# A change to a kernel

A Trainium2 kernel in raw Bass. Each change is traced through the code before it is run; then its result is given, and at the end why.

## The inputs

From the reference program:

~~~python
D_MODEL = 1024
BATCH = 1
SEQ = 256
DEPTH = 1
CTX_LEN = 256
GRID_W = 64
A_CHUNK = 2 * GRID_W
A_WIDTH = D_MODEL
A_GROUPS = 8
A_GROUP_DIM = A_WIDTH // A_GROUPS
GLA_HEADS = 4
GLA_DK = D_MODEL // 2
GLA_DV = D_MODEL
GLA_HEAD_K = GLA_DK // GLA_HEADS
GLA_HEAD_V = GLA_DV // GLA_HEADS
GLA_GATE_RANK = 16
GLA_TAU = 16.0
GLA_CHUNK = 64
N_EXPERTS = 16
N_EXPERT_GROUPS = 4
EXPERTS_PER_GROUP = N_EXPERTS // N_EXPERT_GROUPS
TOP_K = 2
D_EXPERT = 3 * D_MODEL // 2
MOE_BLOCK = 128
EPS = 1e-6
IN_SIZES = (2 * A_WIDTH, GLA_DK, GLA_DK, GLA_DV, GLA_DV, GLA_GATE_RANK, GLA_GATE_RANK, 2 * D_MODEL)
IN_COLS = sum(IN_SIZES)
DEPTH_2 = 2
CHUNK = 64
DN_HEADS = 8
DN_DK = 128
DN_DV = 128
DN_WIDTH = DN_HEADS * DN_DK
CONV_K = 4
SA_HEADS = 8
SA_HD = 128
SA_WIDTH = SA_HEADS * SA_HD
IDX_HEADS = 8
IDX_HD = 64
TOPK_MAX = 256
Q_BLOCK = 128
XA_HEADS = 4
XA_HD = 256
XA_WIDTH = XA_HEADS * XA_HD
N_MEM = 256
ROPE_THETA = 500000.0
ROPE_DIV = 4
N_BRANCH = 3
NORM_EPS = 1e-6
def setup_inputs(seed=0):
    out = dict(first_inputs(seed))
    for name, value in second_inputs(seed + 1).items():
        if name != "x":
            out[name + "_2"] = value
    return out
def setup_inputs(seed=0):
    import zlib
    import numpy as np
    out = dict(_drawn_inputs(seed))
    spreads = {}
    factors = {'g_norm1': 2.859,
     'b_gate2': 3.742,
     'gla_norm_g': 5.618,
     'sgu_ln_g': 8.0,
     'sgu_ln_b': 5.76,
     'sgu_b': 6.18,
     'b_branch': 8.0,
     'norm_mem_2': 8.0,
     'dn_norm_2': 13.623,
     'norm_final_2': 8.02,
     'g_norm2': 3.353,
     'b_router': 2.779,
     'norm_ffn_2': 5.645}
    for name, (base, spread) in spreads.items():
        noise = np.random.default_rng([zlib.crc32(name.encode()), seed]).standard_normal(out[name].shape)
        drawn = base * np.exp(spread * noise) if base else spread * noise
        out[name] = __import__('jax').numpy.asarray(drawn.astype(out[name].dtype))
    for name, factor in factors.items():
        out[name] = (out[name] * factor).astype(out[name].dtype)
    return out
~~~

## The kernel

This version passes the check below. Parts that the changes do not touch are left out, as marked.

~~~python
import numpy as np
import concourse.bass as bass
from concourse import mybir
from contextlib import ExitStack
F32 = mybir.dt.float32
F32R = mybir.dt.float32r
I32 = mybir.dt.int32
AF = mybir.ActivationFunctionType
OP = mybir.AluOpType
AX = mybir.AxisListType
ACT_SETS = [{AF.Exp, AF.Tanh}, {AF.Tanh, AF.Sigmoid}, {AF.Tanh, AF.Silu, AF.Sin}, {AF.Tanh, AF.Gelu_apprx_tanh}, {AF.Ln}, {AF.Sqrt}]
ANY_SET = {AF.Copy, AF.Identity, AF.Square, AF.Abs, AF.Relu}
T = 256
KT = 8
# ... lines 15 to 24 left out
def constants():
    p, f = np.meshgrid(np.arange(128), np.arange(128), indexing="ij")
    m = {"one": p >= 0, "eye": p == f, "le": p <= f, "ge": p >= f, "lt": p < f, "gt": p > f}
    small = np.zeros((128, 128), np.float32)
# ... lines 29 to 37 left out
        self.sem, self.count, self.used, self.at = sem, count, False, 0
def flat(waits):
    for w in waits:
        if isinstance(w, Tok):
            yield w
        elif w is not None:
            yield from flat(w)
def latest(waits):
    return max((w.at for w in flat([waits])), default=0)
class Stream:
    def __init__(self, sem):
        self.sem, self.q, self.at = sem, [], 0
    def do(self, fn, *waits, tok=None, ns=100):
        t, ws = tok or Tok(), list(flat(waits))
# ... lines 52 to 54 left out
        t.at = self.at = max(self.at, latest(ws) + 60) + ns
# ... lines 56 to 59 left out
        for _, _, t in self.q:
# ... lines 61 to 75 left out
        self.t, self.free = t, []
class Part:
    def __init__(self, hi, lo):
        self.hi, self.lo, self.tok = hi, lo, {}
# ... lines 80 to 85 left out
class Lane:
    def __init__(self, *parts):
        self.parts, self.pending = list(parts), None
    def step(self):
        while self.parts:
            self.pending = next(self.parts[0], "end")
            if self.pending != "end":
                return
            self.parts.pop(0)
    def due(self):
        if callable(self.pending):
            return 0 if self.pending() else None
        return latest(self.pending)
class Program:
    NB = 6
    SLOT = 4096
    def __init__(self, nc, A, ctx):
        self.nc, self.A, self.ctx = nc, A, ctx
# ... lines 104 to 106 left out
        ctx.enter_context(nc.sbuf_tensor("arena", [128, 53200], F32))
        self.banks = [Bank(ctx.enter_context(nc.psum_tensor(f"bank{i}", [128, 512], F32))) for i in range(8)]
# ... lines 109 to 111 left out
        self.small = self.at("small", 3584, [512])
# ... lines 113 to 117 left out
        self.ONE, self.EYE = self.mask["one"], self.mask["eye"]
        self.sm = self.cst[:, 128 * len(MASKS):128 * len(MASKS) + 128]
        self.EPS = self.sm[:, 0:1]
# ... lines 121 to 123 left out
        self.lanes = []
    def sem(self, n):
        return self.ctx.enter_context(self.nc.semaphore(n))
    def at(self, name, off, shape, dt=F32):
        return self.nc.alloc_sbuf_tensor_at(name, [128] + shape, dt, offset=BASE + 4 * off)
    def col(self, n, i=0, k=1):
        return self.pf[:, COL[n] + i:COL[n] + i + k]
    def mm(self, out, l, r, start, stop, *w):
        k = 1 if l.dtype == F32R else 4
        return self.pe.do(lambda e: e.matmul(out, l, r, start=start, stop=stop, skip_group_check=True), *w,
                          ns=max(k * r.free_size(), (k + 1) // 2 * l.free_size()) / 2.4)
# ... lines 135 to 137 left out
    def af(self, out, i, func, *w, bias=0.0, scale=1.0, accum=None):
        ns = 93 * (1 + (not isinstance(scale, float)) + (not isinstance(bias, float))) + 0.83 * i.free_size()
        if func not in ANY_SET:
            if not any(func in s for s in self.sets):
                self.sets, ns = [s for s in ACT_SETS if func in s], ns + 1283
            self.sets = [s for s in self.sets if func in s]
        return self.act.do(lambda e: e.activation(out, i, func, bias=bias, scale=scale, accum_out=accum), *w, ns=ns)
    def acp(self, out, i, *w):
        return self.act.do(lambda e: e.copy(out, i), *w, ns=80 + 0.83 * i.free_size())
    def tt(self, out, a, b, op, *w, on=None):
        s = on or self.dve
        return s.do(lambda e: e.tensor_tensor(out, a, b, op), *w, ns=70 + 1.04 * out.free_size() * (1 if s is self.dve else 2))
    def ts(self, out, a, s1, s2, o1, o2, *w, on=None):
        s = on or self.dve
        if s2 is None:
            return s.do(lambda e: e.tensor_scalar(out, a, s1, None, o1), *w, ns=130 + 0.8 * out.free_size())
        return s.do(lambda e: e.tensor_scalar(out, a, s1, s2, o1, o2), *w, ns=130 + 0.8 * out.free_size())
    def stt(self, out, a, s, b, o1, o2, *w, rev1=False):
        return self.dve.do(lambda e: e.scalar_tensor_tensor(
            out=out, in0=a, scalar=s, in1=b, op0=o1, op1=o2, reverse1=rev1), *w, ns=130 + 1.04 * out.free_size())
    def cp(self, out, i, *w, on=None):
        return (on or self.dve).do(lambda e: e.tensor_copy(out, i), *w, ns=70 + 0.52 * out.free_size())
    def rcp(self, out, i, *w):
        return self.dve.do(lambda e: e.reciprocal(out, i), *w, ns=70 + 6.3 * out.free_size())
# ... lines 162 to 167 left out
    def dma(self, q, out, src, sem, count, *w):
        t = q.do(lambda e: e.dma_start(out, src).then_inc(sem, 16), *w, tok=Tok(sem, count), ns=60)
        t.at = self.bus = max(self.bus, t.at + 1500) + out.free_size() * out.shape[0] * 4 / 360
        return t
    def load(self, out, src, *w, q=None):
        self.nload += 1
        return self.dma(q or self.sp, out, src, self.sem(f"load{self.nload}"), 16, *w)
    def add_slot(self, i, off, *free):
        s = Slot(self.at(f"slot{i}", off, [self.SLOT]), self.at(f"slot{i}r", off, [self.SLOT], F32R), self.sem(f"ring{i}"), i)
        self.idle.append((s, list(flat(free))))
        self.pump()
    def pump(self):
        while self.want_ and self.idle:
# ... lines 181 to 186 left out
            for view, src in parts:
                s.n += 16
                t = self.dma(self.sp, view(s.t), src, s.sem, s.n, free)
# ... lines 190 to 193 left out
    def release(self, key, *read):
        s, _ = self.held.pop(key)
# ... lines 196 to 212 left out
        part.tok[k] = [th, tl]
    def bank(self):
# ... lines 215 to 218 left out
    def call(self, fn):
        self.todo.append(("call", fn))
# ... lines 221 to 225 left out
    def step(self):
        for t in self.todo:
# ... lines 228 to 233 left out
            s, ld = self.held[t[1]]
# ... lines 235 to 239 left out
        elif t[0] == "plain":
            s, ld = self.held[t[1]]
# ... lines 242 to 247 left out
    def unit(self, key, c0, n, xs, tm, evac, last, view=None):
        st = {}
        def part(h):
            def f(q):
# ... lines 252 to 254 left out
                for j, (xp, bk) in enumerate(zip(xs, st["b"])):
                    first = h == 0
                    for g in range(2 if tm else n // 128):
                        gs = slice(128 * g, 128 * g + 128)
                        for k in range(4):
                            kk = 4 * h + k
                            for w, v, wt in ((q.hi, xp.hi, q.th), (q.hi, xp.lo, q.th), (q.lo, xp.hi, q.tl)):
# ... lines 262 to 264 left out
                                first = False
# ... lines 266 to 275 left out
    def units(self, key, w, c0, xs, tm, evac):
        self.mixed((key, w, c0, xs, tm, evac))
    def mixed(self, *loads, load=True):
        for key, w, c0, *_ in loads if load else ():
            self.want(key, [self.block(w, c0)])
        for u in range(2):
            for key, w, c0, xs, tm, evac in loads:
                self.unit(key, 256 * u, 256, xs, tm, lambda xp, b, c, t, c0=c0, evac=evac: evac(xp, b, c0 + c, t), u == 1)
    def side_step(self, now=None):
        self.lanes = [l for l in self.lanes if l.parts]
# ... lines 286 to 289 left out
    def run(self, ratio=1):
        while self.todo:
            self.step()
            for _ in range(ratio):
                self.side_step(self.pe.at)
    @staticmethod
    def need(done, *keys):
        ready = lambda: all(k in done for k in keys)
        if not ready():
            yield ready
# ... lines 300 to 318 left out
def bc(a, n, axis):
    a = a.unsqueeze(axis)
    s = list(a.shape)
    s[axis] = n
    return a.to_broadcast(s)
def phase_a(P):
    A, Z = P.A, P.Z
    mm, tp, af, acp, tt, ts, stt, cp, rcp, fill = P.mm, P.tp, P.af, P.acp, P.tt, P.ts, P.stt, P.cp, P.rcp, P.fill
    col, sm, ONE, EYE, EPS, x = P.col, P.sm, P.ONE, P.EYE, P.EPS, P.x
    LE, GE = P.mask["le"], P.mask["ge"]
    B = P.banks
# ... lines 330 to 336 left out
    hx = Part(hx_hi, new("hx_lo", [KT, T], F32R)[0])
    hc_hi, HC = new("hc_hi", [KT, T], F32R)
    hc = Part(hc_hi, new("hc_lo", [KT, T], F32R)[0])
    ctx, CX = new("ctx", [KT, T])
    kx, QK = new("kx", [4, T])
    qx = new("qx", [4, T])[0]
    vx = new("vx", [2, 1024])[0]
    kc, KC = new("kc", [4, T])
    vc, VC = new("vc", [2, 1024])
    la, LA = new("la", [2, 4, T])
# ... lines 347 to 352 left out
    sguw, SGUW = new("sguw", [8, 128])
    sgub = new("sgub", [8, 128])[0]
    lr, LR = new("lr", [2, T])
    cs, _ = new("cs", [KT, 32])
    md0, MD = new("md0", [16, 32])
    md1, md2 = P.at("md1", MD, [16, 32]), None
    lnr = P.at("lnr", HC, [2, 1024])
    gt_tmp = HC + 2048
    gates = P.at("gates", HC, [16, T])
    bb = P.at("bb", CX, [2, 4, T])
# ... lines 363 to 366 left out
    ob = Part(P.at("ob_hi", LA, [KT, T], F32R), P.at("ob_lo", VC, [KT, T], F32R))
    m = P.at("m", LC, [KT, T])
    mp = Part(P.at("m_hi", QK, [KT, T], F32R), P.at("m_lo", LC, [KT, T], F32R))
    mod = P.small[:, 0:64]
    sqx = P.at("sqx", UU, [KT, T])
    sqc = P.at("sqc", ZV, [KT, T])
# ... lines 373 to 379 stand in the diff
    stage1 = [P.at(f"stage1{i}", WLR + 512 * i, [512]) for i in range(2)]
    l_pf = P.load(P.pf[:], A["cols"])
    l_cst = P.load(P.cst[:], A["cst"])
    l_mem = P.load(mem[:], A["memT"])
    w_mod = lambda g, i: [(lambda t: t[:, 0:4096].rearrange("p (k n) -> p k n", k=2),
                           A["w_mod"][256 * i:256 * i + 256, 2048 * g:2048 * g + 2048].rearrange("(k p) n -> p k n", p=128))]
    kv = lambda l, i: (("kv", l, i), A["w_mem_kv"][l], 512 * i, [(mem0, mem1)[l]], i >= 2, ev_kv(l))
    kv_load = lambda i, zone: P.want(("kv", 0, i), [P.block(A["w_mem_kv"][0], 512 * i)], zone)
    kv_load(0, 3)
    kv_load(1, 3)
    for i in range(3):
# ... lines 391 to 396 stand in the diff
    P.want(("mod", 0, 1), w_mod(0, 1), 30)
    f_lr = fill(wlr[:], 0.0, on=P.pool)
    f_g2 = fill(wg2[0:64, :], 0.0, on=P.pool)
# ... lines 400 to 406 stand in the diff
    c0 = af(cs[:, :, 0], col("c", 0, 8), AF.Silu, l_pf, f_cs)
    c1 = af(cs[:, :, 1], col("c_ctx", 0, 8), AF.Silu, l_pf, f_cs)
    bank_mod = B[3]
    def mod_part(g, i):
        def f(s, ld):
            t = None
            w = s[:, 0:4096].rearrange("p (k t j n) -> p k t j n", k=2, t=16, j=4)
            for k in range(2):
                for j in range(4):
                    t = mm(bank_mod.t[32 * j:32 * j + 32, :].rearrange("p (t n) -> p t n", t=16),
                           cs[:, 2 * i + k, :], w[:, k, :, j, :], i == 0 and k == 0, i == 3 and k == 1,
                           ld, c1, c0, bank_mod.free if i == 0 else None)
            mods[g] = t
            return t
        return f
    mods, modcol = {}, {}
    def mod_done(g, md, *w):
        t = P.dve.do(lambda e: e.transpose(md[:].rearrange("p t n -> p (t n)"), bank_mod.t[:, :]), mods[g], *w)
        bank_mod.free = [t]
        return t
    def rstd(src, sq, out, bank, ld):
        t = af(sq[:], src, AF.Square, ld)
        for k in range(KT):
            t2 = mm(bank.t[:, 0:T], ONE, sq[:, k, :], k == 0, k == KT - 1, t, l_cst, bank.free)
        t = af(out, bank.t[:, 0:T], AF.Sqrt, t2, bias=EPS, scale=1.0 / 1024)
        bank.free = [t]
        return rcp(out, out, t)
    def staggered(part, src, scaled, *w):
        th = {}
        for k in range(KT + 1):
            if k < KT:
                t = scaled(k)
                th[k] = [t, acp(part.hi[:, k, :], src[:, k, :], t, *w)]
            if k:
# ... lines 441 to 446 stand in the diff
    def ev_kv(l):
        def f(xp, b, c, t):
            n, j = nst[0] // 2 + 1, c // 256
# ... lines 450 to 495 stand in the diff
        j = (c - 2560) // 128
        done["k", xp is hx, j // 2] = r = acp(pa((kx if xp is hx else kc)[:, j:j + 2, :]), b[:], t, done["start"])
        return r
    def ev_v(xp, b, c, t):
        c -= 3072
        done["v", xp is hx, c // 256] = r = cp((vx if xp is hx else vc)[:, :, c:c + 256],
                                              b[:].rearrange("p (a n) -> p a n", a=2), t, done["start"])
        return r
    def ev_q(xp, b, c, t):
        j = (c - 2048) // 128
        done["q", j // 2] = r = af(pa(qx[:, j:j + 2, :]), b[:], AF.Copy, t, done["start"], scale=128 ** -0.5)
# ... lines 507 to 511 left out
    def ev_u(xp, b, c, t):
        done["u", c // 256] = r = af(pa(u[:, c // 128:c // 128 + 2, :]), b[:], AF.Gelu_apprx_tanh, t, done["gla"])
        return r
    def ev_r(xp, b, c, t):
        j = (c - 4096) // 128
        done["r", j // 2] = r = af(pa(rr[:, j:j + 2, :]), b[:], AF.Silu, t, done["gla"])
        return r
    def ev_g(xp, b, c, t):
        j = (c - 5152) // 128
        for a in range(2):
            r = af(gates[:, j + a, :], b[:, 256 * a:256 * a + 256], AF.Sigmoid, t, done["ln"], done["gla"],
                   bias=col("b_branch", j + a))
        done["g", j // 2] = r
        return r
    need = lambda *ks: P.need(done, *ks)
    def lr_part(q):
        t = None
        for r, (xp, bk) in enumerate(((hx, P.bank()), (hc, P.bank()))):
            for k in range(KT):
# ... lines 531 to 537 stand in the diff
    gl = P.at("gl", UU, [8, T])
    S16 = 1.0 / 16
    def decays(r, dst, w):
        for d in range(2):
            tmp = gtmp[:, d]
            ta, tn = [], []
            for g in range(2):
                bk = B[4 + 2 * d + g]
                for a in range(2):
                    h = 2 * g + a
                    t = mm(bk.t[:, 256 * a:256 * a + 256], wg2[32 * d:32 * d + 32, 128 * h:128 * h + 128],
                           lr[32 * d:32 * d + 32, r, :], a == 0, a == 1, done["lr", r], l_g2, bk.free if a == 0 else None)
                for a in range(2):
                    h = 2 * g + a
                    src = bk.t[:, 256 * a:256 * a + 256]
                    ta.append(af(tmp[:, h, :], src, AF.Abs, t, w, bias=col("b_gate2", 4 * d + h)))
                for a in range(2):
                    h = 2 * g + a
                    src = bk.t[:, 256 * a:256 * a + 256]
                    tn.append(ts(dst[:, d, h, :], src, col("b_gate2", 4 * d + h), 0.0, OP.add, OP.min, ta[-1], w))
                bk.free = [tn[-1]]
            t = af(tmp, tmp, AF.Exp, ta, scale=-1.0)
            t = af(tmp, tmp, AF.Ln, t, bias=ONE[:, 0:1])
            done["la", r, d] = tt(dst[:, d], dst[:, d], tmp, OP.subtract, t, tn)
            yield done["la", r, d]
            w = [w, done["la", r, d]]
    def ctx_state(d, h, i):
        e, kt = gl[:, 2 * i, :], gl[:, 2 * i + 1, :].rearrange("p (a n) -> p a n", a=2)
        L = lc[:, d, h, :]
        w = done["la", 1, d]
        t = P.dve.do(lambda s: s.tensor_tensor_scan(e, L, L, 0.0, OP.add, OP.bypass), w, gfree[i])
        if d == 0:
            t = ts(P.small[:, 64 + i:65 + i], e[:, T - 1:T], S16, None, OP.mult, None, t, gfree[i])
            t = af(e, e, AF.Exp, t, bias=P.small[:, 64 + i:65 + i], scale=-S16)
        else:
            t = tt(e, e, L, OP.subtract, t)
            t = af(e, e, AF.Exp, t, scale=S16)
        t = tt(e, e, kc[:, h, :], OP.mult, t, done["k", False, h // 2])
        bk = B[4 + i % 4]
        yield t, bk.free
        for a in range(2):
            t2 = tp(bk.t[:, 128 * a:128 * a + 128], e[:, 128 * a:128 * a + 128], t, bk.free, l_cst)
        t = acp(kt, bk.t[:, 0:256].rearrange("p (a n) -> p a n", a=2), t2, gfree[i])
        yield t
        for a in range(2):
            t2 = mm(bk.t[:, 256:512], kt[:, a, :], vc[:, a, 256 * h:256 * h + 256], a == 0, a == 1, t, bk.free,
                    done["v", False, h])
# ... lines 585 to 596 stand in the diff
        tq, tk, ti, tst = [], [], [], []
        for d in range(2):
            for c in range(2):
                b = bb[:, d, h, 128 * c:128 * c + 128]
                cc = slice(128 * c, 128 * c + 128)
                nm, pm = (sc_mid[i][:, d, h, c:c + 1] for i in range(2))
                tq.append(af(qm[d][:, cc], b, AF.Exp, done["bb"], fr, bias=nm, scale=S16))
                tk.append(af(km[d][:, cc], b, AF.Exp, done["bb"], fr, bias=pm, scale=-S16))
            ti.append(af(qi[d], bb[:, d, h, :], AF.Exp, done["bb"], fr, scale=S16))
            tst.append(af(kst[d], bb[:, d, h, 128 * d:128 * d + 128], AF.Exp, done["bb"], fr,
                          bias=sc_tot[:, d, h, d:d + 1], scale=-S16))
        wk, wq = done["k", True, h // 2], done["q", h // 2]
        mq, mk, mi, ms = [], [], [], []
        for d in range(2):
# ... lines 611 to 613 left out
            mi.append(tt(qi[d], qi[d], q, OP.mult, ti, wq))
        b4, b5, b6, b7 = B[4], B[5], B[6], B[7]
        yield mq, mk, ms, b4.free, b5.free
        for d in range(2):
            for c in range(2):
                cc = slice(128 * c, 128 * c + 128)
                t = mm(b4.t[:, 256 * d + 128 * c:256 * d + 128 * c + 128], km[d][:, cc], qm[d][:, cc], d == 0 and c == 0,
                       d == 1 and c == 1, mq[d], mk[d], b4.free)
        for d in range(2):
            t2 = tp(b5.t[:, 128 * d:128 * d + 128], kst[d], ms[d], b5.free)
        t_kt = acp(gl[:, 6, :], b5.t[:, 0:256], t2)
        t1 = tt(c2(att), b4.t[:, 0:256].rearrange("p (c n) -> p c n", c=2), bc(LE, 2, 1), OP.mult, t, fr)
        t3 = tt(c2(km[0]), b4.t[:, 256:512].rearrange("p (c n) -> p c n", c=2), bc(GE, 2, 1), OP.mult, t)
        t_att = tt(att, att, km[0], OP.add, t1, t3)
        b4.free = [t1, t3]
        yield t_kt, t_att, mi
        for d in range(2):
            t = mm(b5.t[:, 256:512] if d == 0 else b6.t[:, 0:256], kst[d], vx[:, d, 256 * h:256 * h + 256], True, True,
                   t_kt, b6.free, done["v", True, h])
            S1 = km[1] if d == 0 else qm[1]
            t = stt(S1, lc[:, d, h, :], sc_dec[:, d, h, d:d + 1], b5.t[:, 256:512] if d == 0 else b6.t[:, 0:256],
# ... lines 635 to 657 stand in the diff
            t_s = af(sq[j], b7.t[:, 256 * j:256 * j + 256], AF.Square, t)
        b7.free = [t_s]
        yield t_s
        for j in range(2):
            t = mm(b4.t[:, 0:T], ONE, sq[j], j == 0, j == 1, t_s, b4.free)
        rs = qi[0]
        t = af(rs, b4.t[:, 0:T], AF.Sqrt, t, bias=EPS, scale=1.0 / 256)
        b4.free = [t]
        t = rcp(rs, rs, t)
# ... lines 667 to 673 stand in the diff
    def gla():
        yield from need(("lr", 1), ("lr", 0))
        yield from decays(1, lc, [done["start"], hc.tok[KT - 1]])
        yield from decays(0, la, [done["start"], hc.tok[KT - 1]])
        done["decay"] = [done["la", r, d] for r in range(2) for d in range(2)]
        t = None
        tb = []
        for d in range(2):
            for h in range(4):
                for c in range(2):
# ... lines 684 to 690 stand in the diff
                        t = stt(bb[:, d, h, cc], bb[:, d, h, cc], P.small[:, 192 + 2 * h + c:193 + 2 * h + c], L,
                                OP.subtract, OP.subtract, t, rev1=True)
                    tb.append(t)
        yield tb
        b5 = bb[:].rearrange("p d h (c n) -> p d h c n", c=2)
        for d in range(2):
            mid, end = (63, 127) if d == 0 else (64, 0)
            ts(sc_mid[0][:, d], b5[:, d, :, :, mid], -S16, None, OP.mult, None, tb)
            ts(sc_mid[1][:, d], b5[:, d, :, :, mid], S16, None, OP.mult, None, tb)
# ... lines 700 to 721 stand in the diff
                P.split_x(ob, 2 * h + j, o[:, h, j, :], t, done["gla"])
            yield
    def sgu_side():
        yield from need("lnr", *[("zv", i) for i in range(4)])
        yield l_lnr
        st = P.small[:, 208:232].rearrange("p (a b s) -> p a b s", a=2, b=2)
        mv = P.small[:, 232:236].rearrange("p (a s) -> p a s", a=2)
        wz = [done["zv", i] for i in range(4)]
        t1 = []
        for a in range(2):
            t = [P.dve.do(lambda e, a=a, b=b: e.bn_stats(st[:, a, b, :], zv[:, a, 512 * b:512 * b + 512]), wz)
                 for b in range(2)]
            t = P.dve.do(lambda e, a=a: e.bn_aggr(mv[:, a, :], st[:, a].rearrange("p b s -> p (b s)")), t)
            t1.append(t)
        t = af(mv[:, :, 1], mv[:, :, 1], AF.Sqrt, t1, bias=EPS)
        t = rcp(mv[:, :, 1], mv[:, :, 1], t)
        tz = []
        for a in range(2):
            t2 = ts(zv[:, a, :], zv[:, a, :], mv[:, a, 0:1], mv[:, a, 1:2], OP.subtract, OP.mult, t)
            t2 = tt(zv[:, a, :], zv[:, a, :], lnr[:, 0, :], OP.mult, t2, l_lnr)
            tz.append(tt(zv[:, a, :], zv[:, a, :], lnr[:, 1, :], OP.add, t2, l_lnr))
        done["ln"] = tz
        yield from need("gla", *[("u", i) for i in range(4)])
        yield tz, [done["u", i] for i in range(4)]
        tb = []
        for i in range(4):
            bk = B[4 + i]
            for g in range(2):
                for n in range(2):
                    gg = 2 * i + g
                    t = mm(bk.t[:, 256 * g + 128 * n:256 * g + 128 * n + 128], zv[:, n, 128 * gg:128 * gg + 128],
                           sguw[:, gg, :], g == 0 and n == 0, g == 1 and n == 1, tz, l_sgu, bk.free)
            tb.append(t)
        yield tb
        for i in range(4):
            bk = B[4 + i]
            d4 = mix[:, i].rearrange("p (g n t) -> p g n t", g=2, n=2)
            t = tt(d4, bk.t[:].rearrange("p (g n t) -> p g n t", g=2, n=2), bc(sgub[:, 2 * i:2 * i + 2, :], 2, 2),
                   OP.add, tb[i], l_sgu, done["gla"])
            bk.free = [t]
            t = tt(pa(u[:, 2 * i:2 * i + 2, :]), pa(u[:, 2 * i:2 * i + 2, :]), mix[:, i], OP.mult, t, done["u", i])
            for g in range(2):
                P.split_x(sgu, 2 * i + g, u[:, 2 * i + g, :], t, tb)
# ... lines 765 to 780 stand in the diff
    P.plain("mem", mem_again)
    def late_loads():
# ... lines 783 to 790 stand in the diff
    P.modcol = modcol
    gt1 = P.small[:, 32:40]
# ... lines 793 to 799 stand in the diff
        t = mod_done(2, md0, modcol["gt1"], modcol["sh2"])
        t2 = tt(sc2[:, 0], md0[:, 0:8, 0], col("b_mod", 32, 8), OP.add, t)
        modcol["sc2"] = stt(sc2[:, 0], sc2[:, 0], 1.0, col("g_norm2", 0, 8), OP.add, OP.mult, t2)
        modcol["gt2"] = tt(gt2, md0[:, 8:16, 0], col("b_mod", 40, 8), OP.add, t)
    P.until(done, "decay")
    for i in range(2):
        P.units(f"zv{i}", w_in, 1024 + 512 * i, [hx], True, ev_zv)
        mod_load(1, i)
    for i in range(4):
# ... lines 809 to 814 stand in the diff
    P.call(mod1)
    for i in range(2):
        P.units(f"r{i}", w_in, 4096 + 512 * i, [hx], False, ev_r)
        mod_load(2, i)
    P.until(done, "ln")
    for i in range(4):
        P.units(f"g{i}", w_in, 5152 + 512 * i, [hx], False, ev_g)
        if i < 2:
            mod_load(2, 2 + i)
    P.call(mod2)
# ... lines 825 to 828 left out
    def lc_free():
        return [done["gla"]] + [sgu.tok[k] for k in range(KT)]
    def ev_b(xp, b, c, t):
# ... lines 832 to 834 left out
        t = tt(pa(m[:, j:j + 2, :]), pa(m[:, j:j + 2, :]), gb, OP.add, r, done["m", j])
        for a in range(2):
            P.split_x(mp, j + a, m[:, j + a, :], t, done["gla"])
        done["mp"] = t
        return r
    def ev_o(xp, b, c, t):
# ... lines 841 to 847 stand in the diff
    P.call(P.drain)
    for i in range(2):
        P.units(f"wa{i}", A["w_a"], 512 * i, [sgu], False, ev_a)
    for i in range(2):
        P.units(f"wb{i}", A["w_b"], 512 * i, [ob], False, ev_b)
    for i in range(2):
        P.units(f"wo{i}", A["w_o"], 512 * i, [mp], False, ev_o)
    P.gt2, P.sc2, P.modcol, P.doneA, P.doneB = gt2, sc2, modcol, done, {}
def phase_b(P):
    A, Z = P.A, P.Z
    mm, tp, af, acp, tt, ts, stt, cp, rcp, red = P.mm, P.tp, P.af, P.acp, P.tt, P.ts, P.stt, P.cp, P.rcp, P.red
    col, sm, ONE, EPS, x, B = P.col, P.sm, P.ONE, P.EPS, P.x, P.banks
    LT = P.mask["lt"]
    pa = lambda a: a.rearrange("p a t -> p (a t)")
    P.m_free = [P.x_tok[k] for k in range(KT)]
    P.modcol = list(P.modcol.values())
# ... lines 864 to 873 left out
    rs = P.at("rs", Z + 25088, [T])
# ... lines 875 to 877 left out
    P.mkv = P.at("mkv", Z + Layout2.MK, [4096])
    P.mk = P.mkv[:, 0:2048].rearrange("p (k t) -> p k t", k=KT)
    P.mv = P.mkv[:, 2048:4096].rearrange("p (a n) -> p a n", a=2)
    sq = P.at("sq", Z + 16384, [KT, T])
    br = P.small[:, 236:237]
    done = P.doneB
# ... lines 884 to 911 left out
    def route():
# ... lines 913 to 917 left out
        B[4].free = [t]
# ... lines 919 to 935 left out
        L = B[5].t[:, 0:32].rearrange("p (a b) -> p a b", a=2)
        t = red(m_[0], L, OP.max, t2)
        t = tt(prob, L, b16(m_[0]), OP.subtract, t)
        B[5].free = [t]
# ... lines 940 to 984 left out
        t2 = stt(posm, pb[:, 0:32].rearrange("p (a b) -> p a b", a=2), 1.0, am, OP.add, OP.mult, t)
        t = cp(cnt, pb[:, 32:48], t)
        B[5].free = [t]
# ... lines 988 to 1034 left out
        bk = B[3 + part]
# ... lines 1036 to 1039 left out
        bk.free = [r]
# ... lines 1041 to 1058 left out
        bk = B[6]
# ... lines 1060 to 1063 left out
        bk.free = [done["selT", e]]
# ... lines 1065 to 1067 left out
        B[5].free = [t]
# ... lines 1069 to 1091 left out
        P.call(lambda e=e: hidden(e, 0))
# ... lines 1093 to 1101 left out
        P.call(lambda e=e: combine(e))
# ... lines 1103 to 1105 left out
        P.kv_tok = P.load(P.mkv[:], A["kv"][:, 0, :], P.kv_done, done["down", 15], q=P.pool)
# ... lines 1107 to 1140 left out
    def more():
# ... lines 1142 to 1173 left out
        for n, w, j, bk, o, st in (("g", "w_eg", 0, 0, 0, True), ("g", "w_eg", 1, 0, 256, False), ("u", "w_eu", 0, 1, 0, True),
                                   ("u", "w_eu", 1, 1, 256, False), ("g", "w_eg", 2, 2, 0, True), ("u", "w_eu", 2, 2, 256, False)):
            w3 = W[:].rearrange("p (k n) -> p k n", k=8)
            ld = weights(lambda ex, w=w, j=j: A[w][bass.ds(ex, 1), :, 512 * j:512 * j + 512].rearrange(
# ... lines 1178 to 1182 left out
        for part, (g_, u_) in enumerate(((B[0].t[:], B[1].t[:]), (B[2].t[:, 0:256], B[2].t[:, 256:512]))):
# ... lines 1184 to 1191 left out
        for j in range(3):
            w3 = W[:].rearrange("p (k n) -> p k n", k=4)
            ld = weights(lambda ex, j=j: A["w_ed"][bass.ds(ex, 1), 512 * j:512 * j + 512, :].rearrange(
# ... lines 1195 to 1213 left out
        before = list(flat([done["comb", 15], [done["y", g] for g in range(4)], done["selT", 15]]))
# ... lines 1215 to 1228 left out
        B[4].free = [t]
# ... lines 1230 to 1235 left out
N_CC = 128 * len(C_MASKS) + 32
# ... lines 1237 to 1262 left out
class Layout2:
    KQ, V = (4096, 10240), (6144, 12288)
    CC, ROPE = 8192, 9152
    D, G, U, TT = 13312, 14848, 17920, 18944
    ODN, XQ = 19968, 22016
    IQ, SMT, IK, SCORE, RELU = 24064, 25088, 25344, 25600, 25984
# ... lines 1269 to 1271 left out
def small_weights(P, l, *w):
    A, Z = P.A, P.Z
# ... lines 1274 to 1279 left out
def prepare_c(P, *w):
    A, Z, L = P.A, P.Z, Layout2
    tt, ts, stt, cp, af = P.tt, P.ts, P.stt, P.cp, P.af
    cc = P.cc = P.at("cc", Z + L.CC, [N_CC])
    rope = P.rope = P.at("rope", Z + L.ROPE, [4, T])
    P.cm = {n: cc[:, 128 * i:128 * i + 128] for i, n in enumerate(C_MASKS)}
    o = 128 * len(C_MASKS)
    cs = P.ccol = {n: cc[:, o + i:o + i + 1] for i, n in enumerate(C_SMALL)}
    P.e16 = cc[:, o + 16:o + 32]
    P.l_cc = l_cc = P.load(cc[:], A["cstc"], *w, q=P.pool)
    posi = P.nc.alloc_sbuf_tensor_at("posi", [128, T], I32, offset=BASE + 4 * (Z + L.TURNS))
    l_pos = P.load(posi[:], A["positions"].partition_broadcast(128), *w, q=P.pool)
    P.wsm = [small_weights(P, 0, *w), None]
    P.hb = P.small[:, 376:424]
    P.hb_tok = ts(P.hb, P.col("b_gate_2", 0, 48), 0.5, None, OP.mult, None)
# ... lines 1295 to 1312 left out
        P.rope_tok = [t]
    P.lanes.append(Lane(tables()))
def phase_c(P, out):
    A, Z, L = P.A, P.Z, Layout2
    mm, tp, af, acp, tt, ts, stt, cp, rcp, red = P.mm, P.tp, P.af, P.acp, P.tt, P.ts, P.stt, P.cp, P.rcp, P.red
    col, sm, ONE, EYE, EPS, x, B = P.col, P.sm, P.ONE, P.EYE, P.EPS, P.x, P.banks
    LE, cm, l_cc, rope, hb = P.mask["le"], P.cm, P.l_cc, P.rope, P.hb
    pa = lambda a: a.rearrange("p a t -> p (a t)")
    at = lambda n, o, s, dt=F32: P.at(n, Z + o, s, dt)
# ... lines 1322 to 1345 left out
    rs = at("rs_", L.RELU, [T])
# ... lines 1347 to 1356 left out
        P.pe_read[i] = [P.pe_read[i], P.doneB["down", 15]]
    SW16 = list(range(16, 32)) + list(range(16))
    SW8 = list(range(8, 16)) + list(range(8)) + list(range(16, 32))
    def rotate(a, n, ci, tmp, mask_, *w):
        p = a.shape[0]
        cos, sin = (bc(rope[0:p, 2 * ci + j, :], n, 1) for j in range(2))
        t0 = P.dve.do(lambda e: e.stream_shuffle(tmp, a, mask_), *w)
        t1 = tt(tmp, tmp, sin, OP.mult, t0, P.rope_tok)
        t2 = tt(a, a, cos, OP.mult, t0, P.rope_tok)
# ... lines 1366 to 1375 left out
        B[7].free = [t]
# ... lines 1377 to 1382 left out
    def layer(l):
        done = {}
        w_in = A["w_in_2"][l]
        need = lambda *ks: P.need(done, *ks)
# ... lines 1387 to 1494 left out
        def delta(g):
# ... lines 1496 to 1631 left out
            X, Y_, W = bank
# ... lines 1633 to 1819 left out
        def wb(br, i, part, first=False, last=False):
# ... lines 1821 to 1830 left out
        P.lanes = [Lane(strengths(), delta(0), delta(1)),
                   Lane(index(), memory(0), memory(2), chosen(0), chosen(2), chosen(4), chosen(6)),
                   Lane(memory(1), memory(3), best(), chosen(1), chosen(3), chosen(5), chosen(7))]
# ... lines 1834 to 1849 left out
        P.mixed(dq(1), wb(2, 0, XA, first=True))
# ... lines 1851 to 1938 left out
    P.alog_free, P.maskb_free, P.sm_free = [], [], []
# ... lines 1940 to 1949 left out
def build(nc, A, out, stop=None):
    with ExitStack() as ctx:
        A = dict(A, kv=nc.dram_tensor("kv", (128, 2, 4096), F32, kind="Internal").ap())
        P = Program(nc, A, ctx)
# ... lines 1954 to 1998 left out
~~~

## The check

Each version is built for the chip and then run in the instruction-level simulator with its race detector on. The run must end, and the outputs must be finite and agree with the reference within bounds. A version can fail by a data race, a semaphore race, a deadlock, NaN or inf, wrong values, a read of memory that it has not written, or a refusal by the build. The simulator fills memory that was never written with NaN and refuses most reads of bytes that still belong to an earlier tile. The race detector takes semaphore waits and drains, with what follows from them, as order. Queue order serves between TensorE's matmuls and transposes, except in the row-tile case below; on another engine it does not order a compute instruction's write after an earlier compute instruction's read, whatever the distance. It also counts as data races, when nothing orders them, two engines on one PSUM bank and 32-partition quadrant, reads included; two matmuls from different row tiles of one tiling mode into one bank and quadrant; and two Pool instructions in which different Q7 cores both read or both write the same 16 partitions, the cores being counted from each operand's start partition. A wait on an engine's compute instruction covers its earlier compute instructions. Most reads of SBUF or PSUM bytes last written under another tensor's name are refused, padding included.

## Change 1, to the kernel above

~~~diff
--- before.py
+++ after.py
@@ -373,7 +373,7 @@
     rsx = P.at("rsx", LR, [T])
     rsc = P.at("rsc", LR + T, [T])
     mem, memsq = P.at("mem", HX + 2048, [KT, T]), P.at("memsq", HX, [KT, T])
-    rsm = P.small[:, 256:512]
+    rsm, rsmt = P.small[:, 256:512], P.small[:, 238:240]
     mem0 = Part(P.at("mem0_hi", KC, [KT, T], F32R), P.at("mem0_lo", SGUW, [KT, T], F32R))
     stage0 = [P.at(f"stage0{i}", KC + 2048 + 512 * i, [512]) for i in range(2)]
     mem1 = Part(P.at("mem1_hi", HC, [KT, T], F32R), P.at("mem1_lo", HC + 2048, [KT, T], F32R))
@@ -391,6 +391,7 @@
         P.add_slot(i, P.R0 + P.SLOT * i)
     P.add_slot(20, LA)
     P.add_slot(21, QK)
+    P.add_slot(22, HC)
     l_x = P.load(x[:], A["xT"])
     P.want(("mod", 0, 0), w_mod(0, 0))
     kv_load(2, 30)
@@ -400,7 +401,7 @@
     f_cs = fill(cs[:], 0.0, on=P.pool)
     l_lr = [P.load(wlr[:, :, 32 * d:32 * d + 16], A["w_lr"][:, :, 16 * d:16 * d + 16], f_lr) for d in range(2)]
     l_g2 = [P.load(wg2[32 * d:32 * d + 16, :], A["w_gate2"][d], f_g2) for d in range(2)]
-    kv_load(3, 3)
+    kv_load(3, 30)
     P.want(("mod", 0, 2), w_mod(0, 2))
     P.want(("mod", 0, 3), w_mod(0, 3))
     l_ctx = P.load(ctx[:], A["ctxT"])
@@ -441,6 +442,16 @@
                 t, h = th[k - 1]
                 part.tok[k - 1] = [h, tt(part.lo[:, k - 1, :], src[:, k - 1, :], part.hi[:, k - 1, :].bitcast(F32), OP.subtract,
                                          t, h, *w)]
+    sqm = af(memsq[:], mem[:], AF.Square, l_mem)
+    bk = B[5]
+    for k in range(KT):
+        t = mm(bk.t[:, 0:T], ONE, memsq[:, k, :], k == 0, False, sqm, l_cst)
+    for a in range(2):
+        for k in range(KT):
+            t = mm(bk.t[:, T + a:T + a + 1], memsq[:, k, 128 * a:128 * a + 128], ONE[:, 0:1], False, k == KT - 1)
+    t = [af(rsm, bk.t[:, 0:T], AF.Sqrt, t, bias=EPS, scale=1.0 / 1024), af(rsmt, bk.t[:, T:T + 2], AF.Sqrt, t, bias=EPS, scale=1.0 / 1024)]
+    bk.free = t[1:]
+    t_rm = [rcp(rsm, rsm, t), rcp(rsmt, rsmt, t)]
     done, nst = {}, [0]
     P.stage = [P.sem("stage0"), P.sem("stage1")]
     P.kv_done = [None, None]
@@ -450,46 +461,61 @@
             s = nst[0] % 2
             nst[0] += 1
             st = (stage0, stage1)[l][s]
-            r = acp(st[:], b[:], t, P.kv_done[s], done["lr", 1] if l else None)
+            w = [t, t_rm, P.kv_done[s], done["lr", 1] if l else None]
             if j < 4:
+                r = tt(st[:].rearrange("p (a n) -> p a n", a=2), b[:].rearrange("p (a n) -> p a n", a=2), bc(rsm, 2, 1), OP.mult, w)
                 dst, src = A["kv"][:, l, 512 * j:512 * j + 512], st[:]
             else:
+                for a in range(2):
+                    r = af(st[:, 256 * a:256 * a + 256], b[:, 256 * a:256 * a + 256], AF.Copy, w, scale=rsmt[:, a:a + 1])
                 dst = A["kv"][:, l, 2048:4096].rearrange("p (a n) -> p a n", a=2)[:, :, 256 * (j - 4):256 * (j - 4) + 256]
                 src = st[:].rearrange("p (a n) -> p a n", a=2)
             P.kv_done[s] = P.dma(P.pool, dst, src, P.stage[s], 16 * n, r)
             return r
         return f
-    t_rm = rstd(mem[:], memsq, rsm, B[5], l_mem)
-    staggered(mem0, mem, lambda k: stt(mem[:, k, :], mem[:, k, :], col("norm_mem_2", k), rsm, OP.mult, OP.mult, t_rm))
+    staggered(mem0, mem, lambda k: ts(mem[:, k, :], mem[:, k, :], col("norm_mem_2", k), None, OP.mult, None, sqm, l_pf))
     memtok = list(flat(mem0.tok.values()))
-    for i in range(2):
-        P.mixed(kv(0, i), load=False)
+    P.mixed(kv(0, 0), load=False)
     norms = {}
     nx = P.at("nx", UU, [KT, T])
     ncx = P.at("ncx", ZV, [KT, T])
     def norm_in(r):
         src, sq, rs, n, bank, ld = ((x, sqx, rsx, nx, B[4], l_x), (ctx, sqc, rsc, ncx, B[5], l_ctx))[r]
-        t = rstd(src[:], sq, rs[:], bank, ld)
+        t = af(sq[:], src[:], AF.Square, ld)
+        yield
+        for k in range(KT):
+            t2 = mm(bank.t[:, 0:T], ONE, sq[:, k, :], k == 0, k == KT - 1, t, l_cst, bank.free)
+        t = af(rs[:], bank.t[:, 0:T], AF.Sqrt, t2, bias=EPS, scale=1.0 / 1024)
+        bank.free = [t]
+        t = rcp(rs[:], rs[:], t)
         norms[r] = tt(n[:], src[:], bc(rs[:], KT, 1), OP.mult, t)
-    P.call(lambda: norm_in(0))
+        yield
+    nin = [norm_in(0), norm_in(1)]
+    sc = mod.rearrange("p (a k r) -> p a k r", a=4, k=8)[:, 0:2]
+    def mod0():
+        done["start"] = [mods[0], P.kv_done]
+        t = mod_done(0, md0)
+        t1 = tt(sc[:, 1], md0[:, 0:8, 0:2], bc(col("b_mod", 0, 8), 2, 2), OP.add, t)
+        t0 = tt(sc[:, 0], md0[:, 8:16, 0:2], bc(col("b_mod", 8, 8), 2, 2), OP.add, t)
+        t0 = stt(sc[:, 0], sc[:, 0], 1.0, bc(col("g_norm1", 0, 8), 2, 2), OP.add, OP.mult, t0)
+        modcol["1"] = [t0, t1]
+    def h_in(r):
+        src, part = ((nx, hx), (ncx, hc))[r]
+        staggered(part, src, lambda k: ts(src[:, k, :], src[:, k, :], sc[:, 0, k, r:r + 1], sc[:, 1, k, r:r + 1],
+                                      OP.mult, OP.add, norms[r], modcol["1"]), memtok, done["start"])
+    P.call(lambda: next(nin[0]))
+    P.mixed(kv(0, 1), load=False)
+    P.call(lambda: next(nin[0]))
     P.plain(("mod", 0, 0), mod_part(0, 0))
     P.mixed(kv(0, 2), load=False)
     P.plain(("mod", 0, 1), mod_part(0, 1))
+    P.call(lambda: next(nin[1]))
     P.mixed(kv(0, 3), load=False)
     P.plain(("mod", 0, 2), mod_part(0, 2))
-    P.call(lambda: norm_in(1))
+    P.call(lambda: next(nin[1]))
     P.plain(("mod", 0, 3), mod_part(0, 3))
-    P.run(0)
-    t_nx, t_nc = norms[0], norms[1]
-    done["start"] = [mods[0], P.kv_done]
-    t = mod_done(0, md0)
-    sc = mod.rearrange("p (a k r) -> p a k r", a=4, k=8)[:, 0:2]
-    t1 = tt(sc[:, 1], md0[:, 0:8, 0:2], bc(col("b_mod", 0, 8), 2, 2), OP.add, t)
-    t0 = tt(sc[:, 0], md0[:, 8:16, 0:2], bc(col("b_mod", 8, 8), 2, 2), OP.add, t)
-    t0 = stt(sc[:, 0], sc[:, 0], 1.0, bc(col("g_norm1", 0, 8), 2, 2), OP.add, OP.mult, t0)
-    for r, (src, part) in enumerate(((nx, hx), (ncx, hc))):
-        staggered(part, src, lambda k, r=r, src=src: ts(src[:, k, :], src[:, k, :], sc[:, 0, k, r:r + 1], sc[:, 1, k, r:r + 1],
-                                                    OP.mult, OP.add, norms[r], t0, t1), memtok)
+    P.call(mod0)
+    P.call(lambda: h_in(0))
     w_in = A["w_in"]
     pa = lambda a: a.rearrange("p a t -> p (a t)")
     def ev_k(xp, b, c, t):
@@ -531,7 +557,7 @@
                 for w, v, wt in ((q.hi, xp.hi, q.th), (q.hi, xp.lo, q.th), (q.lo, xp.hi, q.tl)):
                     t = mm(bk.t[:, 0:T], w[:, k, :], v[:, k, :], k == 0 and w is q.hi and v is xp.hi,
                            k == KT - 1 and w is q.lo, wt, xp.tok[k], bk.free)
-            done["lr", r] = acp(lr[0:64, r, :], bk.t[0:64, 0:T], t, t_nx, t_nc)
+            done["lr", r] = acp(lr[0:64, r, :], bk.t[0:64, 0:T], t, norms.values())
             bk.free = [done["lr", r]]
         return t
     gtmp = P.at("gtmp", ZV, [2, 4, T])
@@ -585,12 +611,13 @@
         done["s", d, h] = cp(L, bk.t[:, 256:512], t2)
         bk.free = [done["s", d, h]]
         gfree[i] = [done["s", d, h]]
-    gfree = [[t_h for t_h in hx.tok[KT - 1]] for _ in range(4)]
-    tm_ = {}
+    gfree = [[] for _ in range(4)]
+    gl2 = P.at("gl2", SGUW, [8, T])
+    gls, xfree = [gl, gl2], [[], []]
     def x_head(h):
+        gl, tm_, fr = (gls[h % 2], {}, xfree[h % 2])
         q, k = qx[:, h, :], kx[:, h, :]
         c2 = lambda a: a.rearrange("p (c n) -> p c n", c=2)
-        fr = gfree[0]
         qm, km, qi = ([gl[:, 3 * d + i, :] for d in range(2)] for i in range(3))
         kst = [gl[:, 6, 128 * d:128 * d + 128] for d in range(2)]
         att = gl[:, 7, :]
@@ -635,23 +662,16 @@
                     OP.mult, OP.add, t, done["s", d, h], t1, t3)
             (b5 if d == 0 else b6).free = [t, t_kt]
             tm_[d] = t
-        first = True
+        yield tm_[0], tm_[1], b7.free
         for j in range(2):
             js = slice(128 * j, 128 * j + 128)
             for c in range(2):
                 cc = slice(128 * c, 128 * c + 128)
                 out = b7.t[:, 256 * j + 128 * c:256 * j + 128 * c + 128]
-                mm(out, vx[:, c, 256 * h + 128 * j:256 * h + 128 * j + 128], att[:, cc], first, False, t_att, b7.free)
-                first = False
+                mm(out, vx[:, c, 256 * h + 128 * j:256 * h + 128 * j + 128], att[:, cc], j == 0 and c == 0, False, t_att, b7.free)
                 mm(out, lc[:, c, h, js], qi[c][:, cc], False, False, mi[c], done["s", c, h])
-        yield tm_[0], tm_[1]
-        for j in range(2):
-            js = slice(128 * j, 128 * j + 128)
-            for c in range(2):
-                cc = slice(128 * c, 128 * c + 128)
                 S1 = km[1] if c == 1 else qm[1]
-                t = mm(b7.t[:, 256 * j + 128 * c:256 * j + 128 * c + 128], S1[:, js], qi[1 - c][:, cc], False,
-                       j == 1 and c == 1, tm_[0], tm_[1])
+                t = mm(out, S1[:, js], qi[1 - c][:, cc], False, j == 1 and c == 1, mi[1 - c], tm_[0], tm_[1])
         t_o = acp(pa(o[:, h]), b7.t[:], t, done["ctx"])
         sq = [km[0], qm[0]]
         for j in range(2):
@@ -667,7 +687,7 @@
         for j in range(2):
             t = stt(o[:, h, j, :], o[:, h, j, :], col("gla_norm_g", 2 * h + j), rs, OP.mult, OP.mult, t, t_o)
         done["o", h] = t
-        gfree[0] = [t]
+        xfree[h % 2] = [t]
     sc_mid = [P.small[:, 128 + 16 * i:144 + 16 * i].rearrange("p (d h c) -> p d h c", d=2, h=4) for i in range(2)]
     sc_tot = P.small[:, 160:176].rearrange("p (d h c) -> p d h c", d=2, h=4)
     sc_dec = P.small[:, 176:192].rearrange("p (d h c) -> p d h c", d=2, h=4)
@@ -684,7 +704,7 @@
                     cc = slice(128 * c, 128 * c + 128)
                     L = la[:, d, h, cc]
                     t = P.dve.do(lambda s, a=bb[:, d, h, cc], L=L: s.tensor_tensor_scan(a, L, L, 0.0, OP.add, OP.bypass),
-                                 done["la", 0, d], t_nc)
+                                 done["la", 0, d])
                     if d == 1:
                         t = ts(P.small[:, 192 + 2 * h + c:193 + 2 * h + c], bb[:, d, h, 128 * c + 127:128 * c + 128], 1.0,
                                None, OP.mult, None, t)
@@ -700,22 +720,28 @@
             t = ts(sc_tot[:, d], b5[:, d, :, :, end], S16, None, OP.mult, None, tb)
         done["bb"] = af(sc_dec[:], sc_tot[:], AF.Exp, t)
         yield
-        for h in range(4):
+    def heads(r):
+        yield from need("bb")
+        for h in (r, r + 2):
             yield from need(("k", False, h // 2), ("v", False, h))
             gs = [ctx_state(d, h, 2 * (h % 2) + d) for d in range(2)]
             while gs:
                 w = [next(g, "end") for g in gs]
-                gs = [g for g, r in zip(gs, w) if r != "end"]
+                gs = [g for g, t in zip(gs, w) if t != "end"]
                 if gs:
                     yield w
-        done["ctx"] = [done["s", d, h] for d in range(2) for h in range(4)]
-        gfree[0] = list(flat(gfree))
-        for h in range(4):
+        done["ctx", r] = [done["s", d, h] for d in range(2) for h in (r, r + 2)]
+        yield from need(("ctx", 1 - r))
+        done["ctx"] = [done["ctx", 0], done["ctx", 1]]
+        if r == 0:
+            xfree[0] = [done["ctx"], gfree]
+        for h in (r, r + 2):
             yield from need(("k", True, h // 2), ("q", h // 2), ("v", True, h))
             yield from x_head(h)
-            yield
+        done["gla", r] = [done["o", r], done["o", r + 2]]
+        yield from need(("gla", 1 - r))
         done["gla"] = [done["o", h] for h in range(4)]
-        for h in range(4):
+        for h in (r, r + 2):
             yield from need(("r", h))
             t = tt(pa(o[:, h]), pa(o[:, h]), pa(rr[:, 2 * h:2 * h + 2, :]), OP.mult, done["r", h], done["o", h])
             for j in range(2):
@@ -765,16 +791,17 @@
             done["sgu"] = t
             yield
     mix = P.at("mix", LC, [4, 512])
-    P.lanes = [Lane(gla()), Lane(sgu_side())]
+    P.lanes = [Lane(gla()), Lane(heads(0)), Lane(heads(1)), Lane(sgu_side())]
+    P.units("q", w_in, 2048, [hx], False, ev_q)
+    P.call(lambda: h_in(1))
     P.source("lr", wlr[:], wlr_lo[:], l_lr, 8, lr_part)
     P.units("k", w_in, 2560, [hx, hc], False, ev_k)
     for i in range(2):
         P.units(f"v{i}", w_in, 3072 + 512 * i, [hx, hc], True, ev_v)
-    P.units("q", w_in, 2048, [hx], False, ev_q)
     l_lnr, l_sgu = [], []
     def mem_again(s, ld):
         m3 = s[:, 0:2048].rearrange("p (k t) -> p k t", k=KT)
-        staggered(mem1, m3, lambda k: stt(m3[:, k, :], m3[:, k, :], col("norm_mem_2", 8 + k), rsm, OP.mult, OP.mult, ld),
+        staggered(mem1, m3, lambda k: ts(m3[:, k, :], m3[:, k, :], col("norm_mem_2", 8 + k), None, OP.mult, None, ld),
                   done["v", False, 3])
         return mem1.tok.values()
     P.want("mem", [(lambda t: t[:, 0:2048].rearrange("p (k t) -> p k t", k=KT), A["memT"])])
@@ -783,8 +810,10 @@
         w = [P.pe.last]
         for i, n in enumerate(("sgu_ln_g", "sgu_ln_b")):
             l_lnr.append(P.load(lnr[:, i, :], A[n].partition_broadcast(128), w, q=P.pool))
-        l_sgu.extend([P.load(sguw[:], A["sgu_wT"], q=P.pool), P.load(sgub[:], A["sgu_b"].partition_broadcast(128), q=P.pool)])
         done["lnr"] = l_lnr
+    def sgu_loads():
+        l_sgu.extend([P.load(sguw[:], A["sgu_wT"], done["gla"], q=P.pool),
+                      P.load(sgub[:], A["sgu_b"].partition_broadcast(128), done["gla"], q=P.pool)])
     def mod_load(g, i):
         P.want(("mod", g, i), w_mod(g, i))
         P.plain(("mod", g, i), mod_part(g, i))
@@ -793,7 +822,7 @@
     gt2 = P.small[:, 56:64]
     sc2 = P.small[:, 40:56].rearrange("p (a k) -> p a k", a=2)
     def mod1():
-        t = mod_done(1, md0, t0, t1)
+        t = mod_done(1, md0, modcol["1"])
         modcol["gt1"] = tt(gt1, md0[:, 0:8, 0], col("b_mod", 16, 8), OP.add, t)
         modcol["sh2"] = tt(sc2[:, 1], md0[:, 8:16, 0], col("b_mod", 24, 8), OP.add, t)
     def mod2():
@@ -809,6 +838,7 @@
         P.mixed(kv(1, i))
     P.call(late_loads)
     P.until(done, "gla")
+    P.call(sgu_loads)
     for i in range(2):
         P.units(f"u{i}", w_in, 512 * i, [hx], False, ev_u)
         mod_load(1, 2 + i)
@@ -841,7 +871,7 @@
         j = c // 128
         for a in range(2):
             r = stt(x[:, j + a, :], b[:, 256 * a:256 * a + 256], gt1[:, j + a:j + a + 1], x[:, j + a, :], OP.mult, OP.add, t,
-                    modcol["gt1"], t_nx)
+                    modcol["gt1"], norms[0])
             P.x_tok[j + a] = r
         return r
     P.x_tok = {}
~~~

### Trace

1. Hunks in order.
 - `rsmt = P.small[:, 238:240]` is new.
 - Slot 22 is at `HC`, and kv block 3 takes zone 30.
 - The mem rstd is now built by hand in `B[5]`: columns 0:T, then T and T+1.
 - `ev_kv` applies the scale, on DVE for K and ACT for V. mem0 no longer carries rstd.
 - `norm_in` becomes a two-step generator. `mod0` and `h_in` become calls, and `P.run(0)` is gone.
 - `done["lr", r]` waits on `norms.values()`.
 - `gfree` starts empty. `gl2` is at `SGUW`, and `xfree` is kept per head parity.
 - `x_head` does all its bank 7 matmuls after a yield.
 - The bb scan loses `t_nc`.
 - Lanes `heads(0)` and `heads(1)` replace the serial head loops.
 - q moves before lr, and `h_in(1)` follows q.
 - `mem_again` drops rsm.
 - The sgu loads wait for `done["gla"]`.
 - `mod1` and `ev_o` change token names.

2. Mem statistics. The first matmul has start=True and clears the written bits of all of bank 5. Columns 256 and 257 then begin with start False, find clear bits, overwrite, and add for k=1..7. By the Trainium skill's PSUM page, `last_mm` has no effect on hardware, and `mm` passes `skip_group_check=True`, so the early stop at a=0 is harmless. The output for a is [128,1], with lhsT `memsq[:, k, 128a:128a+128]`: token sums down the partitions, as the V blocks need. Only the k-loop matmuls name `sqm, l_cst`; PE order carries this to the others. Both Sqrt reads of bank 5 are on ACT, and `bk.free = t[1:]` is the later one. This closes.

3. Scale. For j<4, `b` is (2 channel tiles, 256 tokens), and `bc(rsm, 2, 1)` matches it. For j>=4 the partition is the token, and `rsmt[:, a:a+1]` is right. Both wait `t_rm`. Stage reuse waits `P.kv_done[s]`, and the DMA waits the last ACT write, which covers the first. In the printed lines `mv` ends at 236 and `br` is 236:237, so 238:240 is free there.

4. Is mem overwritten while the square reads it? `ts(mem...)` waits `sqm`. Does hx overwrite memsq while PE reads it? `h_in` passes `done["start"]`, which holds `mods[0]`, a later PE instruction. Closed.

5. Slot 22 covers HC..HC+4096, that is hc_hi and hc_lo. Its user is kv block 3, whose matmuls precede mod (0,3) on PE. `h_in(1)` writes hc after `done["start"]`. The zone rule is in left-out lines; the loads are requested in the order of use.

6. Empty `gfree`. The first write into `gl` (UU, formerly nx) waits `done["la", 1, d]`. That follows an ACT Abs behind `done["lr", 1]`. The earlier `done["lr", 0]` follows PE reads that waited all of `hx.tok`. So both the ACT and the DVE reads of nx are covered. The bb scan over ctx waits `la, 0`, which descends from `norms.values()`. Closed. `gl2` over mem0_lo: its first write waits `done["bb"]`, which descends from the lr matmuls, after kv(0,·) on PE. The sgu loads now wait for gla. Closed.

7. Context states in two lanes. i is 2*(h%2)+d, so lane 0 holds banks 4 and 5 and lane 1 holds banks 6 and 7, with disjoint pairs of gl rows. The mutual `need(("ctx", 1 - r))` keeps both x phases after both ctx phases are issued. `xfree[0]` carries ctx and gfree. Closed.

8. x_head in two lanes. Both instances use `b4, b5, b6, b7 = B[4], B[5], B[6], B[7]`. Call the segments A (exps and products), B (bank 4 matmuls, bank 5 transposes, evacuation), C (S1) and D (bank 7). Segment B has
 `t2 = tp(b5.t[:, 128 * d:...], kst[d], ms[d], b5.free)`, `t_kt = acp(gl[:, 6, :], b5.t[:, 0:256], t2)`, `b4.free = [t1, t3]`, and then `yield t_kt, t_att, mi`.
 `b5.free` is not updated before that yield. Only segment C sets `(b5 if d == 0 else b6).free = [t, t_kt]`. With one lane nothing came between B and C on bank 5. Can the other lane's B come there now?

9. Interleaving. Say lane 1 finishes ctx last. It finds ctx 0 present and issues A for h=1. Lane 0's pending callable then has `due()` 0, so it issues A for h=0. The mirrored case also puts both A's first. Next is B of one lane, h. Its `t_att` is a DVE instruction queued behind the other lane's A products, since `mi` and its peers are already on that queue. Its `t_kt` is queued on ACT behind the other lane's exps. So C of lane h falls due no earlier than about the time the other lane's B does. Whether `side_step` takes the lowest due or goes round the lanes, B then B is the natural order. The body of `side_step` is left out, so this is strong but not absolute.

10. Order in B(0), B(1). PE in B(1) waits `mq, mk`, `b4.free` = [t1, t3] of head 0, `ms`, and a stale `b5.free`. t1 and t3 are DVE instructions that wait on the bank 4 matmuls and `fr`, not on t_kt of head 0. `ms` of head 1 descends from ACT exps issued before that t_kt, so it covers nothing later. The transposes of head 1 therefore write bank 5 columns 0:256 with nothing ordering them after ACT's read of the same bytes. A main-stream matmul between the two could carry a wait on later ACT work by chance. The same window recurs for heads 2 and 3, and `P.until(done, "gla")` leaves stretches where side work runs alone.

11. The same interleaving meets C(0): `mm(b5.t[:, 256:512], ..., t_kt, b6.free, ...)` waits for head 0's t_kt and not for head 1's, which ACT may still be doing from bank 5 columns 0:256. The bytes differ, but it is one bank and the same quadrants. The PSUM page requires ordering by bank and quadrant, and the check counts this as a race.

12. The other banks. Bank 4 is released before the yield in B and waited for in E, the sum of squares after D. Bank 6 is waited for and released inside C. Bank 7 is written and read whole in D behind `b7.free`. q, lr and `h_in(1)`: `ev_q` waits `done["start"]`, set by `mod0` earlier in the todo. `flat` iterates `norms.values()` without trouble. These close.

13. Weighing. Arithmetic, legality and space show no fault, and a deadlock has no cycle in the printed lines. The one open fault is bank 5, whose free list is stale across a yield now that two heads interleave. A PE write against an ACT read of bank 5 is the expected first report, unless the left-out stepping rule happens to keep B and C of one head together.

Verdict before the run: it fails with a data race (chance of passing: 17 in 100).

### Result

The version failed with a data race.

~~~text
PsumBankConflict: PSUM bank conflict (core 0): PE WRITE(bank5) and the earlier Activation READ(bank5) both use PSUM bank 5, partitions 0-31, and nothing orders them: the earlier instruction is Activation instruction #174 and engine PE is only synchronized with Activation instructions through #173.
Prior Instruction I-19051 : ACT TensorCopy wait:S[done_pe]>=82 out=[dt.float32@gl_123_set+1536:[[2048, 128], [1, 256]]] in=[dt.float32@bank5_set:[[512, 128], [1, 256]]]  update:S[done_act]++1
Current Instruction I-2388 :  PE Matmult out=[dt.float32@bank5_set:[[512, 128], [1, 128]]] in=[dt.float32@cst_50_set+128:[[896, 128], [1, 128]], dt.float32@gl2_124_set+1536:[[2048, 128], [1, 128]]] start_tensor_calc=True stop_tensor_calc=True is_transpose=True tile_size=(128, 128) tile_position=(0, 0) 
~~~

## Trying a fix

Steps 9 and 10 found this fault: the transpose reads `gl2`, the odd heads' tile, and Activation instruction #174 evacuates `bank5` into `gl`, while PE is synchronized through #173. A repair must publish `t_kt` before the yield, and step 11 needs `b5.free` awaited at S1.

~~~diff
--- before.py
+++ after.py
@@ -653,9 +653,9 @@
         t3 = tt(c2(km[0]), b4.t[:, 256:512].rearrange("p (c n) -> p c n", c=2), bc(GE, 2, 1), OP.mult, t)
         t_att = tt(att, att, km[0], OP.add, t1, t3)
-        b4.free = [t1, t3]
+        b4.free, b5.free = [t1, t3], [t_kt]
         yield t_kt, t_att, mi
         for d in range(2):
             t = mm(b5.t[:, 256:512] if d == 0 else b6.t[:, 0:256], kst[d], vx[:, d, 256 * h:256 * h + 256], True, True,
-                   t_kt, b6.free, done["v", True, h])
+                   t_kt, b5.free, b6.free, done["v", True, h])
             S1 = km[1] if d == 0 else qm[1]
             t = stt(S1, lc[:, d, h, :], sc_dec[:, d, h, d:d + 1], b5.t[:, 256:512] if d == 0 else b6.t[:, 0:256],
~~~

Each PE write to bank 5 now waits for the latest issued reader, whichever head owns it. The S1 matmul waits for both evacuations before its DVE reader replaces the free list. All new waits point to instructions already queued, so no cycle arises. No space is added. The remaining risk is a later fault hidden by this one, such as the longer use of `rsm` by `ev_kv(1)` or left-out code. Chance of passing: 80 in 100.

The patched version passed the check.

The run confirms that the edited lines pass together; neither was tested alone, and no chip ran them. The patch cures the fault but adds more order than needed: at `d == 1` the S1 matmul writes bank 6 yet waits on `b5.free`, so it loses its overlap with the DVE read of bank 5.

## Why change 1 failed

The rule that decides is order by bank and quadrant, from the message and the Trainium skill's PSUM page. Before the change one lane ran the heads one after another, so no other head touched bank 5 between `t_kt` and the S1 matmuls. By that page an overlapping TensorE write and ScalarE read raises `PSUM_COLLISION` and mostly returns wrong data. The transpose can also replace unread bytes. A chip is harmed when they overlap; not run.

The trace in hindsight. The forecast was right, and by the real cause. Steps 8 to 10 decided it, and they hold. Step 9 rested on the left-out body of `side_step`; the result settles that the two segments do interleave. Step 10's doubt about a chance wait from the main stream is settled too, since PE stood one Activation instruction short. Step 11's second fault, the S1 matmul against the other head's evacuation, is not shown by a run of its own; the patched version closes it by naming `b5.free` in that matmul's waits.

To carry over. When a serial chain of heads is split into lanes that share PSUM banks, check at every yield that each shared bank's free list already covers the readers issued before it, unless other waits order the next write after them. Check also that each later write to the bank is ordered after those readers, by its own wait or by one that covers it, and not only after its own head's readers.
